# Stick-breaking attention: causal mask moved from a per-unit Pool select into the score accumulation on TensorE

A Trainium2 kernel in raw Bass, reviewed for correctness before it was run.

## The reference

~~~python
import math
import jax, jax.numpy as jnp
from jax import lax
import numpy as np
D_MODEL = 1024
BATCH = 1
SEQ = 1024
DEPTH = 2
CHUNK = 64
N_META = 16
N_A_LAYERS = DEPTH // 2
N_B_LAYERS = DEPTH - N_A_LAYERS
GDN_HEADS = 8
GDN_HEAD_DIM = 128
GDN_WIDTH = GDN_HEADS * GDN_HEAD_DIM
CONV_WIDTH = 4
SB_HEADS = 16
SB_HEAD_DIM = 64
SB_WIDTH = SB_HEADS * SB_HEAD_DIM
SB_BLOCK = 128
D_FF = -(-(8 * D_MODEL) // (3 * 256)) * 256
GDN_IN_COLS = 4 * GDN_WIDTH + 2 * GDN_HEADS
EPS = 1e-6
kernel_name = "yoco_gdn_stickbreaking_hybrid"
def rms_norm(x, g):
    xf = x.astype(jnp.float32)
    y = xf * lax.rsqrt(jnp.mean(xf * xf, axis=-1, keepdims=True) + EPS)
    return (y * g.astype(jnp.float32)).astype(x.dtype)
def l2_normalize(x):
    return x * lax.rsqrt(jnp.sum(x * x, axis=-1, keepdims=True) + EPS)
def causal_depthwise_conv(x, w):
    L = x.shape[1]
    xp = jnp.pad(x, ((0, 0), (CONV_WIDTH - 1, 0), (0, 0)))
    return sum(xp[:, i:i + L] * w[i] for i in range(CONV_WIDTH))
def gated_delta_chunked(q, k, v, g, beta):
    b, nh, L, dk = q.shape
    dv = v.shape[-1]
    n = L // CHUNK
    q = q.reshape(b, nh, n, CHUNK, dk) * (dk ** -0.5)
    k = k.reshape(b, nh, n, CHUNK, dk)
    v = v.reshape(b, nh, n, CHUNK, dv)
    g = g.reshape(b, nh, n, CHUNK)
    beta = beta.reshape(b, nh, n, CHUNK)
    G = jnp.cumsum(g, axis=-1)
    incl = jnp.tril(jnp.ones((CHUNK, CHUNK), dtype=bool))
    strict = jnp.tril(jnp.ones((CHUNK, CHUNK), dtype=bool), -1)
    diff = G[..., :, None] - G[..., None, :]
    decay = jnp.where(incl, jnp.exp(jnp.where(incl, diff, 0.0)), 0.0)
    kk = jnp.einsum('bhnid,bhnjd->bhnij', k, k)
    lower = jnp.eye(CHUNK, dtype=q.dtype) + jnp.where(strict, beta[..., :, None] * decay * kk, 0.0)
    rhs = jnp.concatenate([beta[..., None] * v, (beta * jnp.exp(G))[..., None] * k], axis=-1)
    sol = lax.linalg.triangular_solve(lower, rhs, left_side=True, lower=True, unit_diagonal=True)
    u_base = sol[..., :dv]
    w_corr = sol[..., dv:]
    attn = jnp.einsum('bhnid,bhnjd->bhnij', q, k) * decay
    q_dec = q * jnp.exp(G)[..., None]
    g_last = G[..., -1]
    k_dec = k * jnp.exp(g_last[..., None] - G)[..., None]
    def step(S, inp):
        u_b, w_c, a_c, qd, kd, gl = inp
        u = u_b - jnp.einsum('bhcd,bhde->bhce', w_c, S)
        o = jnp.einsum('bhcd,bhde->bhce', qd, S) + jnp.einsum('bhij,bhje->bhie', a_c, u)
        S = S * jnp.exp(gl)[..., None, None] + jnp.einsum('bhcd,bhce->bhde', kd, u)
        return S, o
    xs = tuple(jnp.moveaxis(t, 2, 0) for t in (u_base, w_corr, attn, q_dec, k_dec, g_last))
    S0 = jnp.zeros((b, nh, dk, dv), dtype=q.dtype)
    _, o = lax.scan(step, S0, xs)
    return jnp.moveaxis(o, 0, 2).reshape(b, nh, L, dv)
def gdn_mixer(h, w_in, conv_w, a_log, dt_bias, onorm_g, w_out):
    b, L, _ = h.shape
    proj = h @ w_in
    qkv = jax.nn.silu(causal_depthwise_conv(proj[..., :3 * GDN_WIDTH], conv_w)).astype(jnp.float32)
    gate = proj[..., 3 * GDN_WIDTH:4 * GDN_WIDTH].astype(jnp.float32)
    a_in = proj[..., 4 * GDN_WIDTH:4 * GDN_WIDTH + GDN_HEADS].astype(jnp.float32)
    b_in = proj[..., 4 * GDN_WIDTH + GDN_HEADS:].astype(jnp.float32)
    heads = lambda t: t.reshape(b, L, GDN_HEADS, GDN_HEAD_DIM).transpose(0, 2, 1, 3)
    q = l2_normalize(heads(qkv[..., :GDN_WIDTH]))
    k = l2_normalize(heads(qkv[..., GDN_WIDTH:2 * GDN_WIDTH]))
    v = heads(qkv[..., 2 * GDN_WIDTH:])
    g = (-jnp.exp(a_log.astype(jnp.float32)) * jax.nn.softplus(a_in + dt_bias.astype(jnp.float32))).transpose(0, 2, 1)
    beta = jax.nn.sigmoid(b_in).transpose(0, 2, 1)
    front = (-N_META) % CHUNK
    back = (-(front + L)) % CHUNK
    p4 = ((0, 0), (0, 0), (front, back), (0, 0))
    p3 = ((0, 0), (0, 0), (front, back))
    o = gated_delta_chunked(jnp.pad(q, p4), jnp.pad(k, p4), jnp.pad(v, p4), jnp.pad(g, p3), jnp.pad(beta, p3))
    o = o[:, :, front:front + L].transpose(0, 2, 1, 3)
    o = o * lax.rsqrt(jnp.mean(o * o, axis=-1, keepdims=True) + EPS) * onorm_g.astype(jnp.float32)
    o = o * jax.nn.silu(gate.reshape(b, L, GDN_HEADS, GDN_HEAD_DIM))
    return o.reshape(b, L, GDN_WIDTH).astype(h.dtype) @ w_out
def shared_kv(h, norm_g, w_kv):
    b, L, _ = h.shape
    kv = (rms_norm(h, norm_g) @ w_kv).astype(jnp.float32).reshape(b, L, 2, SB_HEADS, SB_HEAD_DIM)
    return kv[:, :, 0].transpose(0, 2, 1, 3), kv[:, :, 1].transpose(0, 2, 1, 3)
def sb_mixer(h, k_sh, v_sh, w_q, w_o):
    b, L, _ = h.shape
    q = (h @ w_q).astype(jnp.float32).reshape(b, L, SB_HEADS, SB_HEAD_DIM).transpose(0, 2, 1, 3)
    pad = (-L) % SB_BLOCK
    Lp = L + pad
    p4 = ((0, 0), (0, 0), (0, pad), (0, 0))
    q, k, v = jnp.pad(q, p4), jnp.pad(k_sh, p4), jnp.pad(v_sh, p4)
    nb = Lp // SB_BLOCK
    q_blocks = q.reshape(b, SB_HEADS, nb, SB_BLOCK, SB_HEAD_DIM).transpose(2, 0, 1, 3, 4)
    key_pos = jnp.arange(Lp)
    scale = SB_HEAD_DIM ** -0.5
    def one_block(args):
        q_blk, blk = args
        q_pos = blk * SB_BLOCK + jnp.arange(SB_BLOCK)
        visible = key_pos[None, :] < q_pos[:, None]
        z = jnp.einsum('bhqd,bhkd->bhqk', q_blk, k) * scale
        log_beta = jax.nn.log_sigmoid(z)
        log_keep = jnp.where(visible, log_beta - z, 0.0)
        log_w = log_beta + lax.cumsum(log_keep, axis=3, reverse=True) - log_keep
        w = jnp.where(visible, jnp.exp(log_w), 0.0)
        return jnp.einsum('bhqk,bhkd->bhqd', w, v)
    o = lax.map(one_block, (q_blocks, jnp.arange(nb)))
    o = o.transpose(1, 2, 0, 3, 4).reshape(b, SB_HEADS, Lp, SB_HEAD_DIM)[:, :, :L]
    o = o.transpose(0, 2, 1, 3).reshape(b, L, SB_WIDTH).astype(h.dtype)
    return o @ w_o
def swiglu(h, w_gate_up, w_down):
    gu = h @ w_gate_up
    return (jax.nn.silu(gu[..., :D_FF]) * gu[..., D_FF:]) @ w_down
def setup_inputs(seed: int = 0) -> dict:
    key = jax.random.key(seed)
    ks = jax.random.split(key, 20)
    f32 = jnp.float32
    dense = lambda k, shape, fan_in: jax.random.normal(k, shape, f32) * (fan_in ** -0.5)
    gain = lambda k, shape: 1.0 + 0.02 * jax.random.normal(k, shape, f32)
    dt = jnp.exp(jax.random.uniform(ks[5], (N_A_LAYERS, GDN_HEADS), f32, math.log(1e-3), math.log(1e-1)))
    return {
        "x": jax.random.normal(ks[0], (BATCH, SEQ, D_MODEL), f32),
        "meta_tokens": jax.random.normal(ks[1], (N_META, D_MODEL), f32),
        "gdn_norm_g": gain(ks[2], (N_A_LAYERS, D_MODEL)),
        "gdn_w_in": dense(ks[3], (N_A_LAYERS, D_MODEL, GDN_IN_COLS), D_MODEL),
        "gdn_conv_w": dense(ks[4], (N_A_LAYERS, CONV_WIDTH, 3 * GDN_WIDTH), CONV_WIDTH),
        "gdn_a_log": jnp.log(jax.random.uniform(ks[6], (N_A_LAYERS, GDN_HEADS), f32, 1.0, 16.0)),
        "gdn_dt_bias": dt + jnp.log(-jnp.expm1(-dt)),
        "gdn_onorm_g": gain(ks[7], (N_A_LAYERS, GDN_HEAD_DIM)),
        "gdn_w_out": dense(ks[8], (N_A_LAYERS, GDN_WIDTH, D_MODEL), GDN_WIDTH),
        "kv_norm_g": gain(ks[9], (D_MODEL,)),
        "w_kv": dense(ks[10], (D_MODEL, 2 * SB_WIDTH), D_MODEL),
        "sb_norm_g": gain(ks[11], (N_B_LAYERS, D_MODEL)),
        "sb_w_q": dense(ks[12], (N_B_LAYERS, D_MODEL, SB_WIDTH), D_MODEL),
        "sb_w_o": dense(ks[13], (N_B_LAYERS, SB_WIDTH, D_MODEL), SB_WIDTH),
        "ffn_norm_g": gain(ks[14], (DEPTH, D_MODEL)),
        "ffn_w_gate_up": dense(ks[15], (DEPTH, D_MODEL, 2 * D_FF), D_MODEL),
        "ffn_w_down": dense(ks[16], (DEPTH, D_FF, D_MODEL), D_FF),
        "final_norm_g": gain(ks[17], (D_MODEL,)),
    }
def reference(x, meta_tokens, gdn_norm_g, gdn_w_in, gdn_conv_w, gdn_a_log, gdn_dt_bias,
              gdn_onorm_g, gdn_w_out, kv_norm_g, w_kv, sb_norm_g, sb_w_q, sb_w_o,
              ffn_norm_g, ffn_w_gate_up, ffn_w_down, final_norm_g):
    b = x.shape[0]
    meta = jnp.broadcast_to(meta_tokens.astype(x.dtype)[None], (b, N_META, D_MODEL))
    h = jnp.concatenate([meta, x], axis=1)
    k_sh = None
    v_sh = None
    for layer in range(DEPTH):
        if layer < N_A_LAYERS:
            h = h + gdn_mixer(rms_norm(h, gdn_norm_g[layer]), gdn_w_in[layer], gdn_conv_w[layer],
                              gdn_a_log[layer], gdn_dt_bias[layer], gdn_onorm_g[layer], gdn_w_out[layer])
        else:
            j = layer - N_A_LAYERS
            h = h + sb_mixer(rms_norm(h, sb_norm_g[j]), k_sh, v_sh, sb_w_q[j], sb_w_o[j])
        h = h + swiglu(rms_norm(h, ffn_norm_g[layer]), ffn_w_gate_up[layer], ffn_w_down[layer])
        if layer == N_A_LAYERS - 1:
            k_sh, v_sh = shared_kv(h, kv_norm_g, w_kv)
    return rms_norm(h, final_norm_g)[:, N_META:]
_drawn_inputs = setup_inputs
def setup_inputs(seed=0):
    import zlib
    import numpy as np
    out = dict(_drawn_inputs(seed))
    spreads = {}
    factors = {'gdn_onorm_g': 4.438,
     'kv_norm_g': 5.395,
     'sb_norm_g': 8.0,
     'ffn_norm_g': 3.021,
     'final_norm_g': 2.872}
    for name, (base, spread) in spreads.items():
        noise = np.random.default_rng([zlib.crc32(name.encode()), seed]).standard_normal(out[name].shape)
        drawn = base * np.exp(spread * noise) if base else spread * noise
        out[name] = __import__('jax').numpy.asarray(drawn.astype(out[name].dtype))
    for name, factor in factors.items():
        out[name] = (out[name] * factor).astype(out[name].dtype)
    return out
~~~

## The kernel before

This version passed the check below.

Parts that the change does not touch are left out, as marked.

~~~python
import concourse.bass as bass
from concourse import mybir
from contextlib import ExitStack
F32 = mybir.dt.float32
F32R = mybir.dt.float32r
BF16 = mybir.dt.bfloat16
ALU = mybir.AluOpType
ACT = mybir.ActivationFunctionType
D = 1024
KT = D // 128
SEQ = 1024
META = 16
L = SEQ + META
GH, GD = 8, 128
FF = 2816
EPS = 1e-6
C = 104
NC = L // C
HG = 4
GW = HG * C
LEVELS = 7
BELOW = [(2, 4, 26, 2), (4, 8, 13, 4), (8, 16, 6, 8), (16, 32, 3, 16), (32, 40, 2, 32)]
WIDTH = [52, 52, 48, 48, 64]
TXW = 2 * C + 256
NEG = -1e30
LOG_EXP = "natural_log_exp_and_others"
QB = SEQ // 128
PAIRS = 8
ALL_CH = [(0, 348), (348, 346), (694, 346)]
SEQ_CH = [(META, 512), (META + 512, 512)]
SEQ_NCH = [(META + 256 * i, 256) for i in range(4)]
FG = FF // 256
# ... lines 33 to 42 left out
P_IN = Phase(32, 4, ALL_CH, None)
P_GO = Phase(8, 4, ALL_CH, P_IN)
P_KV = Phase(16, 4, ALL_CH, P_GO)
P_Q = Phase(8, 4, SEQ_CH, P_KV)
P_O = Phase(8, 4, SEQ_CH, P_Q)
TAKEN0 = {P_IN: 6, P_GO: 102, P_KV: 126, P_Q: 174, P_O: 190}
SMALL = 15
OUT_BANK = [4, 6, 0, 2, 4, 6, 0, 2]
# ... lines 51 to 54 left out
CONSTS = 3 + sum(3 if w > 1 << v else 1 for v in range(LEVELS) for _, _, w in level_blocks(1 << v))
UNITS = [(h, i) for big in (7, 6, 5, 4) for h in range(2) for i in (big, 7 - big)]
NU = len(UNITS)
TURNS = [[(0, 1)], [(0, 2)], [(0, 3)], [(0, 3), (3, 1)], [(0, 4), (4, 1)], [(0, 4), (4, 2)], [(0, 4), (4, 3)],
         [(0, 3), (3, 3), (6, 2)]]
V_PARTS = [(0, 4), (4, 4), (8, 1)]
V_SLOT = {9: 0, 10: 1, 11: 2}
# ... lines 62 to 75 left out
TURN_NO = turn_numbers()
def last_turn(U):
    return TURN_NO["P", U, len(TURNS[UNITS[U % NU][1]]) - 1]
def z_place(U):
    u = U % NU
    n = META + 128 * (UNITS[u][1] + 1)
# ... lines 82 to 86 left out
X_OF = [0, 4, 1, 2, 5, 3, 6]
GP = 2 * FG
DOWN_K = [(0, 4), (4, 4), (8, 3)]
NP = GP + 4 * len(DOWN_K)
RING = (4, 5)
STEPS = [(p, i) for i in (0, 2, 6, 1, 3, 4, 5) for p in range(2)] + [(p, i) for p in range(2, GP) for i in range(7)]
# ... lines 93 to 95 left out
STEP_NO = {s: n for n, s in enumerate(STEPS)}
RAW_DONE = [max(STEP_NO[p, i] for i in range(7) if i != 5) for p in range(NP)]
REFILL_ORDER = [0, 1, 2, 3, 4, 6, 5]
BLOCKS = [(0, 0), (1, 0), (1, 1), (0, 1)]
KEPT = {0: 0, 1: 1, 6: 2, 3: 3, 2: 4, 5: 5, 4: 6}
# ... lines 101 to 106 left out
ADDS = [(p, i, w, r) for p, i in STEPS for w, r in adds(p, i)]
READ_FROM = [max([e + 1 for e in range(a) if ADDS[e][0] == v[0] and ADDS[e][2] == v[3]], default=0) for a, v in enumerate(ADDS)]
FIRST_ADD = {s: min([a for a, v in enumerate(ADDS) if v[:2] == s], default=None) for s in STEPS}
READ_OUT = [max([a + 1 for a, v in enumerate(ADDS) if STEP_NO[v[:2]] <= n], default=0) for n in range(len(STEPS))]
COMPLETE = {(p, b): max(a + 1 for a, v in enumerate(ADDS) if v[0] == p and v[2] == b) for p in range(NP) for b in BLOCKS}
COMPLETE_STEP = {(p, b): max(STEP_NO[v[:2]] for v in ADDS if v[0] == p and v[2] == b) for p in range(NP) for b in BLOCKS}
GATE_STEP = {k: 8 if k == (0, (0, 0)) else COMPLETE_STEP[k] for k in COMPLETE_STEP if k[0] < GP and k[0] % 2 == 0}
FINISH_AT = {}
# ... lines 115 to 123 left out
SUM_AT = {}
# ... lines 125 to 130 left out
SUM_NO = {s: n for n, s in enumerate([(0, 5), (0, 3), (1, 5), (1, 3), (0, 1), (1, 1), (0, 6), (1, 6)]
                                     + [s for n in sorted(SUM_AT) for s in SUM_AT[n]])}
INTO_NO = {s: n for n, s in enumerate([s for n in sorted(FINISH_AT) for s in FINISH_AT[n] if s[0] >= GP])}
TILE_ORDER = [0, 1, 2, 3, 4, 5, 7, 6]
# ... lines 135 to 148 left out
Y_AT = {len(STEPS) - 5: [0, 1], len(STEPS) - 3: [2, 3], len(STEPS) - 2: [4, 5]}
REFILL_AT = {STEP_NO[GP + 4 * c, 0] + (-3, -1, 1, 2, 4, 5, 7)[o]: (c, i) for c in range(len(DOWN_K)) for o, i in enumerate(REFILL_ORDER)}
def trunk(nc, x, meta_tokens, gdn_norm_g, gdn_w_in, gdn_conv_w, gdn_a_log, gdn_dt_bias, gdn_onorm_g,
# ... lines 152 to 154 left out
    s_in = nc.dram_tensor("s_in", (NC, 128, 32 * C), F32).ap()
    s_kh = nc.dram_tensor("s_kh", (8, 128, L), F32).ap()
    s_kl = nc.dram_tensor("s_kl", (8, 128, L), F32).ap()
    s_dv = nc.dram_tensor("s_dv", (8, 128, L), F32).ap()
    s_g = nc.dram_tensor("s_g", (NC, 8, C), F32).ap()
    s_r = nc.dram_tensor("s_r", (NC, 16, C), F32).ap()
    s_a = [nc.dram_tensor(f"s_a{i}", (FG, 7, 128, n // 2), F32).ap() for i, n in ((0, L), (1, SEQ))]
    s_qh = nc.dram_tensor("s_qh", (8, 128, SEQ), F32).ap()
    s_ql = nc.dram_tensor("s_ql", (8, 128, SEQ), F32).ap()
# ... lines 164 to 173 left out
    with ctx:
        def sem(name):
            return ctx.enter_context(nc.semaphore(name))
        def keep(name, shape, dt=F32):
            return ctx.enter_context(nc.sbuf_tensor(name, shape, dt))
# ... lines 179 to 183 left out
        CONV, GN, ON, KVN, SBN, FN, FIN = 0, 96, 104, 105, 113, 121, 137
# ... lines 185 to 232 left out
        for m in mills:
            with ExitStack() as a:
                def ff(name, shape, dt=F32):
                    return a.enter_context(nc.sbuf_tensor(f"{name}_{m.layer}", shape, dt))
                def operand(q):
                    with ExitStack() as b:
                        m.QP[q] = b.enter_context(nc.sbuf_tensor(f"QP{q}_{m.layer}", [128, 4, 2, m.hn], F32R))
                    with ExitStack() as b:
                        m.QF[q] = b.enter_context(nc.sbuf_tensor(f"QF{q}_{m.layer}", [128, 4, 2, m.hn], F32))
                    ff(f"q_space{q}", [128, 8 * m.hn])
                if m.layer:
                    fsq1 = ff("operand_pad", [128, 32])
                    with ExitStack() as b:
                        fo1 = b.enter_context(nc.sbuf_tensor("fo1", [128, QB, D], F32))
# ... lines 247 to 252 left out
                with ExitStack() as b:
                    m.QL3 = b.enter_context(nc.sbuf_tensor(f"QL3_{m.layer}", [128, 4, m.hn], F32R))
# ... lines 255 to 268 left out
                if m.layer:
                    m.sums = [m.sg[:, 0, 1, :], m.sg[:, 1, 1, :]]
                    m.sum_of = m.sums
                    with ExitStack() as b:
                        m.square = b.enter_context(nc.sbuf_tensor("sqt1", [128, m.hn], F32))
# ... lines 274 to 280 left out
        with ExitStack() as a:
            a.enter_context(nc.sbuf_tensor("y_pad", [128, 19168], F32))
            YB = a.enter_context(nc.sbuf_tensor("YB", [128, 2, 2, L], F32R))
            kraw, kWL, kWH = [None] * 4, [None] * 4, [None] * 4
            def kv_slot(s):
                with ExitStack() as b:
                    kraw[s] = b.enter_context(nc.sbuf_tensor(f"kraw{s}", [128, D], F32))
                kWL[s] = a.enter_context(nc.sbuf_tensor(f"kWL{s}", [128, D], F32R))
                kWH[s] = a.enter_context(nc.sbuf_tensor(f"kWH{s}", [128, D], F32R))
            kv_slot(0)
            kv_slot(1)
            a.enter_context(nc.sbuf_tensor("k_pad", [128, 64], F32))
            YA = a.enter_context(nc.sbuf_tensor("YA", [128, 6, 2, L], F32R))
# ... lines 294 to 299 left out
        with ExitStack() as a:
            def over_x(name, shape, dt=F32):
                return a.enter_context(nc.sbuf_tensor(name, shape, dt))
            with ExitStack() as b:
                xin = b.enter_context(nc.sbuf_tensor("xin", [128, 9, D], F32))
                prow = b.enter_context(nc.sbuf_tensor("prow", [128, 128], F32))
                prow2 = b.enter_context(nc.sbuf_tensor("prow2", [24, 128], F32))
                sqx = b.enter_context(nc.sbuf_tensor("sqx", [128, D], F32))
            with ExitStack() as b:
                b.enter_context(nc.sbuf_tensor("xpad", [128, KT, L], F32))
                obuf = b.enter_context(nc.sbuf_tensor("obuf", [128, 2, L], F32))
                with ExitStack() as e:
                    cin = e.enter_context(nc.sbuf_tensor("cin", [128, L + 3], F32))
                lastH = b.enter_context(nc.sbuf_tensor("lastH", [128, D], F32R))
                b.enter_context(nc.sbuf_tensor("cin_pad", [128, L + 3 - D], F32))
                cac = b.enter_context(nc.sbuf_tensor("cac", [128, L], F32))
                rsA = b.enter_context(nc.sbuf_tensor("rsA", [128, L], F32))
                with ExitStack() as e:
                    abT = e.enter_context(nc.sbuf_tensor("abT", [128, L], F32))
                lastL = b.enter_context(nc.sbuf_tensor("lastL", [128, D], F32R))
                b.enter_context(nc.sbuf_tensor("abT_pad", [128, L - D], F32))
                alog = b.enter_context(nc.sbuf_tensor("alog", [C, 8], F32))
                dtb = b.enter_context(nc.sbuf_tensor("dtb", [C, 8], F32))
                t80 = [b.enter_context(nc.sbuf_tensor(f"t80_{i}", [C, NC, 8], F32)) for i in range(3)]
                gts = b.enter_context(nc.sbuf_tensor("gts", [C, NC, 8], F32))
                gT = b.enter_context(nc.sbuf_tensor("gT", [8 * NC, C], F32))
            with ExitStack() as b:
                raw45 = [b.enter_context(nc.sbuf_tensor(f"raw{s}", [128, D], F32)) for s in (4, 5)]
# ... lines 328 to 331 left out
            AH = over_x("AH", [128, 2, L], F32R)
            AL = over_x("AL", [128, 2, L], F32R)
            with ExitStack() as b:
                b.enter_context(nc.sbuf_tensor("sqb_pad", [128, 64], F32))
                sqb = b.enter_context(nc.sbuf_tensor("sqb", [128, 2, KT, 348], F32))
        with ExitStack() as a:
            def att_x(name, shape, dt=F32):
                return a.enter_context(nc.sbuf_tensor(name, shape, dt))
# ... lines 340 to 349 left out
        with ExitStack() as a:
            def head_only(name, shape):
                return a.enter_context(nc.sbuf_tensor(name, shape, F32))
            with ExitStack() as b:
                qk2 = b.enter_context(nc.sbuf_tensor("qk2", [128, L], F32))
                sel = b.enter_context(nc.sbuf_tensor("sel", [128, 16, 32], F32))
                selE = b.enter_context(nc.sbuf_tensor("selE", [128, 32], F32))
                rT = b.enter_context(nc.sbuf_tensor("rT", [128, L // 4], F32))
# ... lines 358 to 360 left out
            EG = [head_only(f"EG{g}", [128, GW]) for g in range(2)]
            rB = head_only("rB", [128, 16, C])
            head_only("rpad0", [128, 8, C])
            KQ = [head_only(f"KQ{g}", [128, HG, 2, C]) for g in range(2)]
            onx = head_only("onx", [128, KT, L])
        XH = keep("XH", [128, KT, L], F32R)
        XL = keep("XL", [128, KT, L], F32R)
        with ExitStack() as a:
            rs = a.enter_context(nc.sbuf_tensor("rs", [128, L], F32))
            sqa = a.enter_context(nc.sbuf_tensor("sqa", [128, L], F32))
            sqt = a.enter_context(nc.sbuf_tensor("sqt", [128, 512], F32))
        with ExitStack() as a:
            def gdn_const(name, shape, dt=F32):
                return a.enter_context(nc.sbuf_tensor(name, shape, dt))
# ... lines 375 to 386 left out
        with ExitStack() as a:
            def att(name, shape, dt=F32):
                return a.enter_context(nc.sbuf_tensor(name, shape, dt))
            def key_query(tag):
                return ([att(f"KL{tag}{i}", [128, L], F32R) for i in range(2)],
                        [att(f"KH{tag}{i}", [128, L], F32R) for i in range(2)],
                        [att(f"QS{tag}{i}", [128, SEQ], F32R) for i in range(2)])
            oT = att("oT", [128, SEQ])
            att("rpad", [128, 16])
            PB = [att("PB0", [128, 1152]), None]
            bias = att("bias", [128, PAIRS, 2, 8])
            att("epad", [128, 400 - 16 * PAIRS])
            set_e = key_query("e")
            Psm = [att("PS0", [128, 640]), None]
            PTb = [att("PTb0", [128, 1056]), None]
            att("tpad", [128, 288])
            set_o = key_query("o")
            dvT1 = att("dvT1", [128, L])
            dV12 = [att(f"dV{i}", [128, 9, 256]) for i in range(2)]
            PB[1] = att("PB1", [128, 1152])
            Psm[1] = att("PS1", [128, 640])
            PTb[1] = att("PTb1", [128, 1056])
            PTs = [att(f"PTs{i}", [128, 544]) for i in range(2)]
        gpad = keep("gpad", [128, 2 * L + 512])
        with ExitStack() as a:
            def core(name, shape, dt=F32):
                return a.enter_context(nc.sbuf_tensor(name, shape, dt))
# ... lines 414 to 422 left out
            LT = pair("LT", [C, 5 * 256 + 160])
# ... lines 424 to 432 left out
            M = pair("M", [C, GW])
            TX = pair("TX", [128, TXW])
            X5 = pair("X5", [C, 256])
            MB = pair("MB", [C, 256])
            Ru = pair("Ru", [C, 512])
            S = pair("S", [128, 512])
# ... lines 439 to 442 left out
        with ExitStack() as a:
            raw = [a.enter_context(nc.sbuf_tensor(f"raw{s}", [128, D], F32)) for s in range(4)] + raw45
        WL = [keep(f"WL{s}", [128, D], F32R) for s in range(4)] + WL45
        WH = [keep(f"WH{s}", [128, D], F32R) for s in range(4)] + WH45
        raw, WL, WH = raw + kraw, WL + kWL, WH + kWH
        raw, WL, WH = raw + raw[3:4], WL + [lastL], WH + [lastH]
        YH = keep("YH", [128, KT, L], F32R)
        YL = keep("YL", [128, KT, L], F32R)
        PS = ctx.enter_context(nc.psum_tensor("PS", [128, 8, 512], F32))
# ... lines 452 to 472 left out
        SQ_END, R_END = 43, 7
# ... lines 474 to 527 left out
        PARTS = [2] * 8 + [1] * 8 + [2] * 8
# ... lines 529 to 532 left out
        def dV_of(j):
            return dV12[j % 2] if j else dV0
        def P_of(U):
            return (PB, Psm)[U % 2][U // 2 % 2]
        def PT_of(U):
# ... lines 538 to 547 left out
        TILES = [(0, META, 8)] + [(META + 128 * t, 128, t) for t in range(8)]
        IN_JOBS = [(h, 2) for h in range(GH)] + [(h, s) for h in range(GH) for s in range(2)] + [(h, 3) for h in range(GH)]
        QKV = 3 * GH
        IN_PLACE = [8 * (1, 0, 2, 3)[s] + h for h, s in IN_JOBS]
        NORMED = range(GH, QKV)
        NORM_JOB = QKV + 1
        LAST = len(IN_JOBS) - 1
        LAST_BANK = [3, 1, 3]
        LAST_SLOT = 10
        GO_ORDER = [(0, 0), (1, 0), (0, 1), (1, 1), (2, 0), (2, 1), (3, 0), (3, 1), (0, 2), (1, 2), (2, 2), (3, 2)] + [(l, ch) for l in range(4, 8) for ch in range(3)]
        GO_BANK = [6, 7, 2, 3, 0, 1, 6, 7, 4, 5] + [i % 6 for i in range(8, 10)] + [i % 6 for i in range(12, 24)]
        GO_PREV = [max([v for v in range(i) if GO_BANK[v] == GO_BANK[i]], default=-1) for i in range(24)]
        PLACE = {P_GO: {lc: i for i, lc in enumerate(GO_ORDER)},
                 P_O: {(l, ch): 2 * l + ch for l in range(8) for ch in range(2)}}
        X_GROUP = [0, 0, 1, 1, 2, 2, 2, 3, 3]
        ON_POOL = (2, 4, 6, 8)
        OPENED = {(0, 0): 1, (1, 0): 2, (0, 1): 3, (1, 1): 4, (0, 2): 5, (1, 2): 6}
        Y_NEED = [(3, 1), (4, 3), (5, 4)]
        @block.sync
        def _(sp):
# ... lines 568 to 630 left out
            for g in range(2):
                sp.wait_ge(cs["up"][g], NC - 1)
                sp.wait_ge(cs["r"][g], NC - 1)
                sp.wait_ge(cs["att"][g], NC)
                sp.wait_ge(cs["op"][g], NC - 1)
                sp.wait_ge(cs["sp"][g], NC - 1)
# ... lines 637 to 645 left out
            def raw_pair(m, p):
                if p < GP:
                    g, up = divmod(p, 2)
                    c0 = FF * up + 256 * g
                    sp.dma_start(m.RAW[p % 2][:, :, :], w_gu[m.layer][:, :, c0:c0 + 256]).then_inc(m.f_raw[p % 2][0], 16)
                else:
                    c, j = divmod(p - GP, 4)
# ... lines 653 to 711 left out
            def load_pair(j):
                KL, KH, QS = keys_of(j)
                for b in range(2):
                    head = slice(64 * b, 64 * b + 64)
                    for half in range(2):
                        rows = slice(64 * half, 64 * half + 64)
                        sp.dma_start(KL[b][rows, :].bitcast(F32), s_kl[j, head]).then_inc(t_load[b], 16)
                        sp.dma_start(QS[b][rows, :].bitcast(F32), (s_qh, s_ql)[half][j, head]).then_inc(t_load[b], 16)
                        sp.dma_start(KH[b][rows, :].bitcast(F32), s_kh[j, head]).then_inc(t_load[b], 16)
            def load_v(j):
                sp.dma_start(dvT_of(j)[:, :], s_dv[j]).then_inc(t_vload, 16)
# ... lines 723 to 730 left out
            for j in range(1, PAIRS):
# ... lines 732 to 735 left out
                if j > 1:
                    sp.wait_ge(t_z, NU * (j - 1))
                for b in range(2):
                    sp.wait_ge(t_load[b], 96 * j)
                load_pair(j)
            sp.wait_ge(t_z, NU * (PAIRS - 1))
            for l in range(4):
                weight(P_O, l)
# ... lines 744 to 758 left out
        def _(pool):
            pool.memset(ones[:, :], 1.0).then_inc(cst, 1)
            pool.memset(ident[:, :], 0.0).then_inc(cst, 1)
            pool.memset(negm[:, :], 0.0).then_inc(cst, 1)
            pool.memset(tri[:, :], 1.0).then_inc(cst, 1)
# ... lines 764 to 975 left out
                pool.wait_ge(t_lo, l + 1)
                if l // 8 != 1:
                    pool.dma_start((s_kh, None, s_qh)[l // 8][m], partH[b][:, 0:n].bitcast(F32)).then_inc(stored[b], 16)
                    pool.dma_start((s_kl, None, s_ql)[l // 8][m], partL[b][:, 0:n].bitcast(F32)).then_inc(stored[b], 16)
                else:
                    pool.dma_start(s_dv[m], partL[b][:, :].bitcast(F32)).then_inc(stored[b], 16)
            def unseen(unit):
                n = z_place(unit)[1]
                last = P_of(unit)[:, n - 128:n]
                pool.wait_ge(t_kp, unit + 1)
                pool.affine_select(out=last, in_=last, compare_op=ALU.is_ge, fill=1.0, base=-1,
                                   pattern=[[-1, 128]], channel_multiplier=1).then_inc(t_km, 1)
            for l in range(23):
                if l == 22:
                    unseen(0)
                    unseen(1)
                    pool.wait_ge(mm_chunk, P_O.mm0)
                    for h in range(2):
                        pool.memset(PTb[h][:, 1024:1056], 0.0).then_inc(t_zero, 1)
                        pool.memset(PTs[h][:, 512:544], 0.0).then_inc(t_zero, 1)
                    unseen(2)
                store(l)
                if l == 19:
                    pool.memset(dV0[:, 0:8, 64:192], 0.0).then_inc(t_zero, 1)
                    pool.memset(dV0[:, 8, :], 0.0).then_inc(t_zero, 1)
            for unit, d in zip((3, 4), dV12):
                unseen(unit)
                pool.memset(d[:, 0:8, 64:192], 0.0).then_inc(t_zero, 1)
                pool.memset(d[:, 8, :], 0.0).then_inc(t_zero, 1)
            store(23)
            for unit in range(5, PAIRS * NU):
                unseen(unit)
            mill(mills[1])
        @block.scalar
        def _(act):
            def hi(s, count):
                act.wait_ge(raw_in[s], count)
                act.activation(WH[s][:, :], raw[s][:, :], ACT.Copy).then_inc(w_hi, 1)
# ... lines 1014 to 1357 left out
            def kept_first(U):
                z0, c1 = z_place(U)[0], z_pieces(U)[-1][0]
                act.wait_ge(t_za, U // 2 + 1)
                if U > 3:
                    act.wait_ge(t_tr, last_turn(U - 4) + 1)
                act.activation(P_of(U)[:, 0:c1], PSf[:, z0:z0 + c1], ACT.Sigmoid, scale=-0.125)
            def kept(U):
                z0, n = z_place(U)
                c0 = 0 if U % 2 else z_pieces(U)[-1][0]
                act.wait_ge(t_z, U + 1)
                if U % 2 and U > 3:
                    act.wait_ge(t_tr, last_turn(U - 4) + 1)
                act.activation(P_of(U)[:, c0:n], PSf[:, z0 + c0:z0 + n], ACT.Sigmoid, scale=-0.125).then_inc(t_kp, 1)
            def take_turned(U, g):
                k0, nb = TURNS[UNITS[U % NU][1]][g]
                n = TURN_NO["P", U, g]
                act.wait_ge(t_tr, n + 1)
# ... lines 1375 to 1380 left out
            def take_values(j, g):
# ... lines 1382 to 1386 left out
                if j > 2:
                    act.wait_ge(t_pv, NU // 2 * (j - 1))
                act.activation(dV_of(j)[0:rows, k0:k0 + nb, :].rearrange("p k (q c) -> p k q c", c=64)[:, :, 0:4:3, :],
                               PS[0:rows, 4 + n % 2, 0:128 * nb].rearrange("p (k q c) -> p k q c", q=2, c=64),
# ... lines 1391 to 1397 left out
            def taken_early(U):
                j, u = divmod(U - 1, NU)
                return 0 < U < PAIRS * NU and U % 4 == 2 and len(TURNS[UNITS[u][1]]) == 1 and (u not in V_SLOT or j == PAIRS - 1)
            for l in range(23):
                if l == 22:
                    take_values(0, 0)
                    take_values(0, 1)
                high_part(l)
                if l < 20:
                    hi_scaled(6 + l % 4, 32 + l + 5)
            take_values(0, 2)
            kept_first(0)
            kept(0)
            kept(1)
            act.wait_ge(mm_chunk, P_O.mm0)
            kept_first(2)
            kept(2)
            for unit in range(PAIRS * NU):
                j, u = divmod(unit, NU)
                parts = len(TURNS[UNITS[u][1]])
                ahead_one = unit + 3 < PAIRS * NU
                if unit == 2:
                    high_part(23)
# ... lines 1421 to 1430 left out
                else:
# ... lines 1432 to 1436 left out
                    for g in range(2, parts):
                        take_turned(unit, g)
                if j < PAIRS - 1:
                    if u in V_SLOT:
                        take_values(j + 1, V_SLOT[u])
# ... lines 1442 to 1448 left out
            def result(ch):
                act.wait_ge(t_ot, 4 * PAIRS - 2 * ch)
                act.activation(XH[:, PAIRS - 1, META + 512 * ch:META + 512 * ch + 512], oT[:, 512 * ch:512 * ch + 512],
                               ACT.Copy).then_inc(t_oh, 1)
# ... lines 1453 to 1456 left out
            for t in range(QB):
                b = OUT_BANK[t]
                act.wait_ge(x_tr, 20 + t + 1)
                act.activation(fo1[:, t, :], PSf[:, 512 * b:512 * b + D], ACT.Square, accum_out=fsq1[:, t:t + 1]).then_inc(sq_r, 1)
                if t % 2:
                    act.wait_ge(sq_r, SQ_END + t + 1)
# ... lines 1463 to 1466 left out
        def _(dve):
# ... lines 1468 to 1500 left out
            dve.sem_inc(y_lo, len(ON_POOL))
            dve.tensor_tensor(pick[:, :], ident[:, 0:16], ident[:, 32:48], ALU.add).then_inc(p_cp, 1)
            dve.wait_ge(p_cp, 3)
            dve.tensor_tensor(pick[:, :], pick[:, :], ident[:, 64:80], ALU.add).then_inc(p_cp, 1)
            dve.wait_ge(ab_in, 16)
            dve.tensor_tensor(wab[:, :, 0:16], wab[:, :, 0:16], pvec[:, GN:GN + KT].unsqueeze(2).broadcast_to([128, KT, 16]),
                              ALU.mult).then_inc(ab_h, 1)
            dve.wait_ge(p_cp, 4)
            dve.tensor_tensor(pick[:, :], pick[:, :], ident[:, 96:112], ALU.add).then_inc(p_cp, 1)
            gain(3, GN, 16)
            for i in (1, 2, 3, 4, 5, 6, 7, 8, 0):
# ... lines 1512 to 1515 left out
                if i == 0:
                    dve.wait_ge(x_rb, 8)
                dve.tensor_scalar(rdiag[:, b, :], ident[:, :], rcol[:, i:i + 1], None, ALU.mult).then_inc(x_dg, 1)
            dve.memset(cin[:, 0:3], 0.0).then_inc(p_cp, 1)
            lo(2, 3)
# ... lines 1521 to 1554 left out
            def first_differences(h, g):
                dve.wait_ge(c_gb, 16 * (h + 1))
                if h:
                    dve.wait_ge(cs["att"][g], h)
                    dve.wait_ge(cs["kd"][g], h)
                for i in range(HG):
# ... lines 1561 to 1623 left out
            def scores(h, g):
# ... lines 1625 to 1636 left out
                dve.tensor_tensor(attn[p][g][:, :].rearrange("p (b h j) -> p b h j", b=2, h=2),
                                  PS[0:C, b0:b0 + 2, 0:GW].rearrange("p b (h w j) -> p b h w j", h=2, w=2)[:, :, :, 1, :],
                                  dec[g][:, :].rearrange("p (b h j) -> p b h j", b=2, h=2), ALU.mult).then_inc(cs["att"][g], 1)
            def keys(h, g):
                dve.wait_ge(cs["tr"][g], h + 1)
# ... lines 1642 to 1646 left out
            def first_m(h, g):
# ... lines 1648 to 1651 left out
                dve.tensor_tensor(split(by_head(MB[g][:, :])[:, :, 0:52], 0), lower(ps3, 0),
                                  lower(ident[0:C, 0:C], 0).unsqueeze(1).broadcast_to([C, HG, 26, 2]), ALU.add).then_inc(cs["mh"][g], 1)
                dve.tensor_tensor(by_head(M[g][:, :]), ps3,
                                  ident[0:C, 0:C].unsqueeze(1).broadcast_to([C, HG, C]), ALU.add).then_inc(cs["u"][g], 1)
            def add_u(c, v, g):
                dve.wait_ge(cs["xu"][g], 6 * c + v + 1)
# ... lines 1658 to 1919 left out
                dve.wait_ge(sq_r, SQ0[P_KV] + ch + 1)
                for i, w in enumerate((4, 2, 1)):
                    dve.wait_ge(acc_r, a + i)
                    dve.tensor_tensor(sqb[:, b, 0:w, 0:n], sqb[:, b, 0:w, 0:n], sqb[:, b, w:2 * w, 0:n], ALU.add).then_inc(acc_r, 1)
            def scan(U):
                n = z_place(U)[1]
                dve.wait_ge(t_km, U + 1)
                P = P_of(U)[:, 0:n][:, ::-1]
                dve.tensor_tensor_scan(P, P, P, 1.0, ALU.mult, ALU.bypass).then_inc(t_p, 1)
            def low_part(l):
                m, b, n = l % 8, l % 2, L if l < 16 else SEQ
                x = obuf[:, b, 0:n]
                if l > 1:
# ... lines 1933 to 1980 left out
            def outputs(j, ch):
                dve.wait_ge(t_pv, NU // 2 * j + 8 - ch)
                if j:
                    dve.wait_ge(t_ol, j)
# ... lines 1985 to 2003 left out
            for ch in (1, 0):
                outputs(PAIRS - 1, ch)
                dve.wait_ge(t_oh, PAIRS + 1 - ch)
                cols = slice(META + 512 * ch, META + 512 * ch + 512)
                dve.tensor_tensor(XL[:, PAIRS - 1, cols], oT[:, 512 * ch:512 * ch + 512], XH[:, PAIRS - 1, cols].bitcast(F32),
# ... lines 2009 to 2013 left out
        def _(pe):
# ... lines 2015 to 2048 left out
            def spread_r(i):
# ... lines 2050 to 2052 left out
                if i == 0:
                    pe.wait_ge(x_r, 2)
                pe.matmul(PS[:, 6 if i < 5 else 7, c0:c0 + n], ones[:, :], rdiag[:, i % 2, 0:n], start=True, stop=True).then_inc(x_rb, 1)
            def decay_products(ch):
                t0, n = ALL_CH[ch]
# ... lines 2058 to 2070 left out
            pe.wait_ge(p_in, 16 * 7)
            pe.transpose(PS[:, 0, 0:121], prow[0:121, :], ident[0:121, 0:121]).then_inc(x_tr, 1)
            pe.transpose(PS[:, 1, 0:24], prow2[:, :], ident[0:24, 0:24]).then_inc(x_tr, 1)
            turn_in(2)
            turn_in(3)
# ... lines 2076 to 2123 left out
            pe.matmul(PS[0:C, 7, 0:8 * NC], tri[:, :], gts[:, :, :].rearrange("p c h -> p (c h)"), start=True, stop=True)
            pe.matmul(PS[0:8 * NC, 6, 0:C], gts[:, :, :].rearrange("p c h -> p (c h)"), tri[:, :], start=True, stop=True).then_inc(sml, 1)
            def last_chunk(ch):
                t0, n = ALL_CH[ch]
# ... lines 2128 to 2139 left out
            def key_products(h, g):
# ... lines 2141 to 2149 left out
                if h == 1 and g == 1:
                    pe.wait_ge(cs["att"][1], 1)
                if h > 1 and g == 0:
                    pe.wait_ge(cs["snew"][0], h - 1)
# ... lines 2154 to 2161 left out
            def turned(h, g):
# ... lines 2163 to 2166 left out
                else:
                    pe.wait_ge(cs["att"][0], h + 1)
                    pe.wait_ge(c_loadv, 16 * (h + 1))
                for i in range(HG):
# ... lines 2171 to 2229 left out
            def from_state(t, g):
# ... lines 2231 to 2233 left out
                else:
                    pe.wait_ge(c_s0, 6)
                pe.wait_ge(cs["att"][1], min(t + 2, NC))
                if t == NC - 1:
                    pe.wait_ge(cs["orn"][g], 2 * t - 1)
# ... lines 2239 to 2247 left out
            def outputs(t, g):
                pe.wait_ge(cs["us"][g], t + 1)
                pe.wait_ge(cs["qk"][g], 2 * t + 2)
                pe.wait_ge(cs["att"][g], t + 1)
                for i in range(HG):
                    y = PS[:, 4 + g, i * C:(i + 1) * C]
# ... lines 2254 to 2264 left out
            def output_sums(t, g):
                pe.wait_ge(cs["oc"][g], 2 * t + 2)
                pe.matmul(PS[:, 4 + g, 0:GW], ones[:, :], osq[g][:, :], start=True, stop=True).then_inc(cs["oss"][g], 1)
            def go_chunk(l, ch):
                t0, n = ALL_CH[ch]
# ... lines 2270 to 2386 left out
            def mill(m):
                ph = m.before
                def product(n):
# ... lines 2390 to 2397 left out
                    for k in range(kn):
# ... lines 2399 to 2404 left out
                        for w, x, first, last in ((wl, xh, k == 0, False), (wh, xl, False, False), (wh, xh, False, k == kn - 1)):
                            if m.halves == 1:
                                done = pe.matmul(acc, w, x, start=first, stop=last)
                            else:
                                pe.matmul(acc[:, 0, :], w, x[:, 0, :], start=first, stop=last)
                                done = pe.matmul(acc[:, 1, :], w, x[:, 1, :], start=first, stop=last)
                    done.then_inc(m.f_mm[0], 1)
                def drained(n):
# ... lines 2413 to 2420 left out
                def half_total(h):
                    pe.wait_ge(acc_r, ACC0[ph] + ph.nch * 7 - (0 if m.layer == 0 or h else 1))
                    if m.layer:
                        pe.matmul(m.total(h), ones[:, :], m.sum_of[h], start=True, stop=True).then_inc(ss_r, 1)
                    else:
                        pe.wait_ge(*drained(h))
                        for s in range(2):
                            done = pe.matmul(m.total(h)[:, s, :], ones[:, :], m.parts(m.sum_of[h])[:, s, :], start=True, stop=True)
                        done.then_inc(ss_r, 1)
                for n in range(len(STEPS)):
# ... lines 2431 to 2437 left out
            def scores(U):
                j, u = divmod(U, NU)
                h, i = UNITS[u]
                KL, KH, QS = keys_of(j)
                z0, n = z_place(U)
                q = QS[h][:, 128 * i:128 * i + 128]
                if u in (0, 2):
                    pe.wait_ge(t_load[u // 2], 96 * (j + 1))
                if U > 1:
                    pe.wait_ge(t_kp, U - 1 if u else U)
                pieces = z_pieces(U)
                for k, (c0, c1) in enumerate(pieces):
                    z = PSf[:, z0 + c0:z0 + c1]
                    pe.matmul(z, q, KL[h][:, c0:c1], start=True, stop=False)
                    m = pe.matmul(z, q, KH[h][:, c0:c1], start=False, stop=True)
                    if U % 2 == 0 and k == len(pieces) - 2:
                        m.then_inc(t_za, 1)
                m.then_inc(t_z, 1)
            def turn_values(j, g):
                k0, nb = V_PARTS[g]
                n = TURN_NO["V", j, g]
                pe.wait_ge(t_vload, 16 * (j + 1))
                if n > 1:
                    pe.wait_ge(t_ca, n - 1)
                else:
                    pe.wait_ge(taken, TAKEN0[P_Q] + 2 * (P_Q.jobs - 2))
                for k in range(nb):
                    rn = META if g == 2 else 128
                    m = pe.transpose(PS[0:rn, 4 + n % 2, 128 * k:128 * k + 128],
                                     dvT_of(j)[:, 128 * (k0 + k):128 * (k0 + k) + rn], ident[:, :])
                m.then_inc(t_tr, 1)
            def turn(U, g):
                i = UNITS[U % NU][1]
                k0, nb = TURNS[i][g]
                n = TURN_NO["P", U, g]
# ... lines 2473 to 2476 left out
                P = P_of(U)
                for k in range(nb):
                    m = pe.transpose(PS[:, 4 + n % 2, 128 * k:128 * k + 128], P[:, 128 * (k0 + k):128 * (k0 + k) + 128], ident[:, :])
                if n == last_turn(U):
                    m = pe.transpose(PS[:, 4 + n % 2, 128 * nb:128 * nb + 128], P[:, 128 * (i + 1):128 * (i + 2)], ident[:, :])
                m.then_inc(t_tr, 1)
            def weigh(U):
                j, u = divmod(U, NU)
                i = UNITS[u][1]
                V, P, r0 = dV_of(j), (PT_of(U - 2), PT_of(U)), tail_of(U)
                bank, c0 = 6 + i // 4, 128 * (i % 4)
                pe.wait_ge(t_ca, last_turn(U) + 1)
                if u < 4 and j:
                    pe.wait_ge(t_ot, 4 * j - 2 + 2 * (u % 2))
                for k in range(i + 1):
                    for h in range(2):
                        pe.matmul(PS[64 * h:64 * h + 64, bank, c0:c0 + 128], V[:, k, 192 * h:192 * h + 64],
                                  P[h][:, 128 * k:128 * k + 128], start=(k == 0), stop=False, tile_position=(0, 64 * h))
                for h in range(2):
                    m = pe.matmul(PS[64 * h:64 * h + 64, bank, c0 + 96:c0 + 128], V[:, i + 1, 192 * h:192 * h + 64],
                                  P[h][:, r0:r0 + 32], start=False, stop=True, tile_position=(0, 64 * h))
                m.then_inc(t_pv, 1)
            def slot(U):
# ... lines 2500 to 2512 left out
            def project():
# ... lines 2514 to 2519 left out
                def total_kv(ch):
                    n = ALL_CH[ch][1]
                    pe.wait_ge(acc_r, ACC0[P_KV] + 3 * ch + 3)
                    if ch == 2:
                        pe.wait_ge(ssln, R0[P_KV] + 1)
                    pe.matmul(PS[:, 6 + ch % 2, 0:n], ones[:, :], sqb[:, ch % 2, 0, 0:n], start=True, stop=True).then_inc(ss_r, 1)
                for l in range(P_KV.jobs + P_Q.jobs):
                    ph, m = (P_KV, l) if l < P_KV.jobs else (P_Q, l - P_KV.jobs)
# ... lines 2528 to 2584 left out
            weigh(PAIRS * NU - 1)
            pe.wait_ge(t_ol, PAIRS - 1)
            for l in range(P_O.jobs):
                pe.wait_ge(w_lo, P_O.job0 + l + 1)
# ... lines 2589 to 2595 left out
_INS = ["x", "meta_tokens", "gdn_norm_g", "gdn_w_in", "gdn_conv_w", "gdn_a_log", "gdn_dt_bias", "gdn_onorm_g",
        "gdn_w_out", "kv_norm_g", "w_kv", "sb_norm_g", "sb_w_q", "sb_w_o", "ffn_norm_g", "ffn_w_gate_up",
        "ffn_w_down", "final_norm_g"]
def kernel(**inputs):
# ... lines 2600 to 2605 left out
    for name in _INS:
        a = _np.ascontiguousarray(inputs[name])
        arrays[f"in_{name}"] = a
        args.append(nc.dram_tensor(f"in_{name}", a.shape, _mybir.dt.from_np(a.dtype), kind="ExternalInput").ap())
    out = nc.dram_tensor("out_0", (1, SEQ, D), _mybir.dt.float32, kind="ExternalOutput").ap()
# ... lines 2611 to 2614 left out
~~~

## The change

The change takes Pool out of the per-unit chain from scores to sigmoid to scan. A 128 by 128 mask holding 0 for visible keys and -2^100 for unseen ones is built once, copied to float32r together with an identity, and added to the diagonal block of each score tile by one extra matmul. The sigmoid with scale -0.125 then yields exactly 1.0 for unseen keys, so the scan on VectorE can start on `t_kp` instead of waiting for Pool. The new tiles take their space out of `epad` and `tpad`, so all other addresses stay as they were.

~~~diff
--- before.py
+++ after.py
@@ -394,13 +394,16 @@
             oT = att("oT", [128, SEQ])
             att("rpad", [128, 16])
             PB = [att("PB0", [128, 1152]), None]
             bias = att("bias", [128, PAIRS, 2, 8])
-            att("epad", [128, 400 - 16 * PAIRS])
+            identR = att("identR", [128, 128], F32R)
+            att("epad", [128, 272 - 16 * PAIRS])
             set_e = key_query("e")
             Psm = [att("PS0", [128, 640]), None]
             PTb = [att("PTb0", [128, 1056]), None]
-            att("tpad", [128, 288])
+            unseenM = att("unseenM", [128, 128])
+            unseenR = att("unseenR", [128, 128], F32R)
+            att("tpad", [128, 32])
             set_o = key_query("o")
             dvT1 = att("dvT1", [128, L])
             dV12 = [att(f"dV{i}", [128, 9, 256]) for i in range(2)]
             PB[1] = att("PB1", [128, 1152])
@@ -978,34 +981,29 @@
                     pool.dma_start((s_kh, None, s_qh)[l // 8][m], partH[b][:, 0:n].bitcast(F32)).then_inc(stored[b], 16)
                     pool.dma_start((s_kl, None, s_ql)[l // 8][m], partL[b][:, 0:n].bitcast(F32)).then_inc(stored[b], 16)
                 else:
                     pool.dma_start(s_dv[m], partL[b][:, :].bitcast(F32)).then_inc(stored[b], 16)
-            def unseen(unit):
-                n = z_place(unit)[1]
-                last = P_of(unit)[:, n - 128:n]
-                pool.wait_ge(t_kp, unit + 1)
-                pool.affine_select(out=last, in_=last, compare_op=ALU.is_ge, fill=1.0, base=-1,
+            def unseen_scores():
+                pool.memset(unseenM[:, :], 0.0).then_inc(t_km, 1)
+                pool.wait_ge(t_km, 1)
+                pool.affine_select(out=unseenM[:, :], in_=unseenM[:, :], compare_op=ALU.is_ge, fill=-2.0 ** 100, base=-1,
                                    pattern=[[-1, 128]], channel_multiplier=1).then_inc(t_km, 1)
             for l in range(23):
+                if l == 20:
+                    unseen_scores()
                 if l == 22:
-                    unseen(0)
-                    unseen(1)
                     pool.wait_ge(mm_chunk, P_O.mm0)
                     for h in range(2):
                         pool.memset(PTb[h][:, 1024:1056], 0.0).then_inc(t_zero, 1)
                         pool.memset(PTs[h][:, 512:544], 0.0).then_inc(t_zero, 1)
-                    unseen(2)
                 store(l)
                 if l == 19:
                     pool.memset(dV0[:, 0:8, 64:192], 0.0).then_inc(t_zero, 1)
                     pool.memset(dV0[:, 8, :], 0.0).then_inc(t_zero, 1)
-            for unit, d in zip((3, 4), dV12):
-                unseen(unit)
+            for d in dV12:
                 pool.memset(d[:, 0:8, 64:192], 0.0).then_inc(t_zero, 1)
                 pool.memset(d[:, 8, :], 0.0).then_inc(t_zero, 1)
             store(23)
-            for unit in range(5, PAIRS * NU):
-                unseen(unit)
             mill(mills[1])
         @block.scalar
         def _(act):
             def hi(s, count):
@@ -1401,8 +1399,12 @@
             for l in range(23):
                 if l == 22:
                     take_values(0, 0)
                     take_values(0, 1)
+                if l == 21:
+                    act.wait_ge(t_km, 2)
+                    act.activation(unseenR[:, :], unseenM[:, :], ACT.Copy).then_inc(t_km, 1)
+                    act.activation(identR[:, :], ident[:, :], ACT.Copy).then_inc(t_km, 1)
                 high_part(l)
                 if l < 20:
                     hi_scaled(6 + l % 4, 32 + l + 5)
             take_values(0, 2)
@@ -1922,9 +1924,9 @@
                     dve.wait_ge(acc_r, a + i)
                     dve.tensor_tensor(sqb[:, b, 0:w, 0:n], sqb[:, b, 0:w, 0:n], sqb[:, b, w:2 * w, 0:n], ALU.add).then_inc(acc_r, 1)
             def scan(U):
                 n = z_place(U)[1]
-                dve.wait_ge(t_km, U + 1)
+                dve.wait_ge(t_kp, U + 1)
                 P = P_of(U)[:, 0:n][:, ::-1]
                 dve.tensor_tensor_scan(P, P, P, 1.0, ALU.mult, ALU.bypass).then_inc(t_p, 1)
             def low_part(l):
                 m, b, n = l % 8, l % 2, L if l < 16 else SEQ
@@ -2448,12 +2450,15 @@
                 pieces = z_pieces(U)
                 for k, (c0, c1) in enumerate(pieces):
                     z = PSf[:, z0 + c0:z0 + c1]
                     pe.matmul(z, q, KL[h][:, c0:c1], start=True, stop=False)
-                    m = pe.matmul(z, q, KH[h][:, c0:c1], start=False, stop=True)
+                    m = pe.matmul(z, q, KH[h][:, c0:c1], start=False, stop=k < len(pieces) - 1)
                     if U % 2 == 0 and k == len(pieces) - 2:
                         m.then_inc(t_za, 1)
-                m.then_inc(t_z, 1)
+                if U == 0:
+                    pe.wait_ge(t_km, 4)
+                pe.matmul(PSf[:, z0 + n - 128:z0 + n], identR[:, :], unseenR[:, :],
+                          start=False, stop=True).then_inc(t_z, 1)
             def turn_values(j, g):
                 k0, nb = V_PARTS[g]
                 n = TURN_NO["V", j, g]
                 pe.wait_ge(t_vload, 16 * (j + 1))
~~~

## The check

The check is the build for the chip, then a run in the instruction-level simulator with its race detector on. The run must end, and the outputs must be finite and agree with the reference within bounds. The ways it can end:

A. it passes
B. a data race: two accesses to the same memory (SBUF, PSUM or DRAM) that nothing orders, a PSUM bank conflict among them
C. a semaphore race: a wait that different increments can meet, or an increment or clear that is not ordered with a wait and can change what the wait sees
D. deadlock or hang: instructions wait on each other for ever, whether the build finds the cycle, the simulator stops, or the run times out
E. NaN or inf turns up in an output or on the way
F. wrong values: finite, but they differ from the reference by more than the check allows
G. a read of memory that was never written or still holds another tile's data, or an access out of bounds
H. the build refuses the kernel: no space, an operand or instruction that the hardware rules do not allow, or a check of the builder such as low-precision accumulation
I. the chip stops the program with an error

## The review, before the run

**Mask arithmetic: safe.** `base=-1, pattern=[[-1, 128]], channel_multiplier=1` keeps 0 where j < p, the strict mask of the reference. With `identR` stationary, the product is `unseenR` row for row. -2^100 is an exact power of two. Times -0.125 it becomes 2^97, whose sigmoid is 1.

**Semaphore counts: safe.** `t_km` gets 1 and 2 from Pool, then 3 and 4 from ScalarE behind `act.wait_ge(t_km, 2)`. TensorE waits for 4 once, at U == 0. `scan` now waits `t_kp >= U + 1`, and `kept` increments it after `kept_first` in the same queue. The `t_zero` increments are unchanged.

**Accumulation flags: acceptable.** The last piece stays open and the mask, on a subset of its columns, closes it. `weigh` already closes an open group with a matmul on `c0 + 96:c0 + 128` alone. The mask output must lie inside one PSUM bank and inside the last piece. `z_place` is partly hidden, so this stays a small doubt, worst for n = 1040.

**Pool running ahead.** Pool no longer paces itself on `t_kp` and reaches `mill(mills[1])` early. The `dV12` memsets remain behind `pool.wait_ge(mm_chunk, P_O.mm0)`. The mill's own waits are hidden.

**Space: sizes add up.** `epad` becomes 144 and `tpad` 32, so `set_e` and `set_o` do not move. A pad is free only within its own overlay, though, so the new tiles must be checked against the others.

**Where the tiles lie,** in floats per partition from the base where `XH` starts:
- `XH` and `XL` end at 16640. In the `att` block, `oT` + `rpad` + `PB0` + `bias` + old `epad` take 2592, `set_e` 6208, `PS0` 640 and `PTb0` 1056.
- `unseenM` is therefore 27136..27264 and `unseenR` 27264..27392. `identR` is 18960..19088.
- In the `YB` block, `y_pad` ends at 19168 and `YB` at 23328. `kWL0`, `kWH0`, `kWL1` and `kWH1` follow at 1024 each, so `kWH1` is 26400..27424.
- The bases agree. Keeping `gpad`, `WL`, `WH`, `YH` and `YL` ends at 44064. The `YB` block with `k_pad`, `YA` and two more slots of 2048 also ends at 44064.

So `unseenM` is columns 736..864 of `kWH1`, and `unseenR` is columns 864..992. `kWH1` is `WH[7]`. `identR` ends 80 floats before `YB`, at a place `sqt` held earlier, which looks harmless.

**Who still uses `WH[7]`.** `hi_scaled(6 + l % 4, 32 + l + 5)` at iteration l prepares job l + 4 in slot 6 + l % 4. Slot 7 therefore serves jobs 1, 5, ..., 17 and 21. Job 21's high weights are written at l = 17, and TensorE reads them, those columns included, until job 21's matmuls end.

**Who writes over them.** Pool runs `unseen_scores()` at `l == 20`, just after `store(19)`, whose visible wait is `pool.wait_ge(t_lo, l + 1)`, that is 20. That covers job 19's low part. `obuf` has two halves and job 21 needs the half job 19 used, so this wait cannot imply that job 21 was even drained. `pool.memset(unseenM[:, :], 0.0)` has no wait on `mm_chunk`. Nothing visible orders it after job 21's reads.

ScalarE has the same gap. It writes `unseenR` at `l == 21` before `high_part(21)`, behind `t_km` and job 20's work. The neighbouring `PTb0` memset does wait `mm_chunk` for `P_O.mm0`, as this overlay requires.

If the memset lands first, some of job 21's query weights become mask values. The race detector should object before any comparison of outputs.

**Late reuse.** `WH3` covers the same bytes in P_O. It also covers `PTb0`, which is needed until `weigh(126)`, after the last scores. That reuse looks ordered.

**Least trusted place:** the `unseenM` and `unseenR` writes at l = 20 and 21, against job 21's reads of `WH[7]`.

A 13%, B 63%, C 2%, D 3%, E 1%, F 7%, G 3%, H 7%, I 1%

Forecast: B

## The result

The version read memory that it had not written, or went out of bounds.

~~~text
RuntimeError: Attempt to read data for sbuf tensor kWH1 (id: 99) accessed memory that's potentially conflicting with
  - unseenM (line 389, 
~~~

## The repair

A later version passed the same check. Against the failing version:

~~~diff
--- before.py
+++ after.py
@@ -982,19 +982,20 @@
                     pool.dma_start((s_kl, None, s_ql)[l // 8][m], partL[b][:, 0:n].bitcast(F32)).then_inc(stored[b], 16)
                 else:
                     pool.dma_start(s_dv[m], partL[b][:, :].bitcast(F32)).then_inc(stored[b], 16)
             def unseen_scores():
                 pool.memset(unseenM[:, :], 0.0).then_inc(t_km, 1)
                 pool.wait_ge(t_km, 1)
                 pool.affine_select(out=unseenM[:, :], in_=unseenM[:, :], compare_op=ALU.is_ge, fill=-2.0 ** 100, base=-1,
                                    pattern=[[-1, 128]], channel_multiplier=1).then_inc(t_km, 1)
             for l in range(23):
-                if l == 20:
+                if l == 21:
+                    pool.wait_ge(mm_chunk, P_Q.mm0 + P_Q.nch * 6)
                     unseen_scores()
                 if l == 22:
                     pool.wait_ge(mm_chunk, P_O.mm0)
                     for h in range(2):
                         pool.memset(PTb[h][:, 1024:1056], 0.0).then_inc(t_zero, 1)
                         pool.memset(PTs[h][:, 512:544], 0.0).then_inc(t_zero, 1)
                 store(l)
                 if l == 19:
                     pool.memset(dV0[:, 0:8, 64:192], 0.0).then_inc(t_zero, 1)
~~~

## Why

**The fault.** `unseenM = att("unseenM", [128, 128])` takes its space from `tpad`, but those bytes also belong to another overlay. By the review's offsets, `unseenM` is 27136..27264 floats, and `kWH1`, which is `WH[7]`, is 26400..27424. So `unseenM` is columns 736..864 of `kWH1`, and `unseenR` is columns 864..992. The tool names `kWH1` and `unseenM`, which confirms that the two share bytes; the columns come from the count alone.

Sharing is allowed only after the last reader of `WH[7]` has finished. Pool builds the mask under `if l == 20:`. Its last visible wait before that is in `store(19)`: `pool.wait_ge(t_lo, l + 1)`, with value 20. That shows that job 19 has been drained. It says nothing of job 21.

**The order of events.**
- `hi_scaled(6 + l % 4, 32 + l + 5)` uses slot 7 at l = 1, 5, 9, 13 and 17. If iteration l prepares job l + 4, the last use is job 21, which is job 5 of P_Q because `P_KV` has 16 jobs.
- ScalarE issues that call at l = 17, ahead of `high_part(19)` in its queue. If job 19's low part follows its high part, as the names suggest, the weights are written before Pool passes `store(19)`.
- Pool then runs `pool.memset(unseenM[:, :], 0.0)` and the `affine_select`. The bytes now belong to `unseenM`.
- A read of `kWH1` follows. Its bytes belong to another tensor, so the simulator refuses it. That is case G.

Earlier users of the slot cannot be the victim. Job 17 precedes job 19 in TensorE's program order, and job 19 is already drained.

**The repair.** `pool.wait_ge(mm_chunk, P_Q.mm0 + P_Q.nch * 6)` is a cure. `P_Q` has two chunks per job, so the value counts 12 chunks past the phase's start: P_Q jobs 0 to 5, l = 16 to 21. Job 21 is the last one, and this agrees with the slot count. Jobs 22 and 23 use slots 8 and 9 and need not be waited for.

The wait puts the overwrite after job 21's matmuls, so it is a real ordering and does not merely quiet the check. ScalarE's write of `unseenR` needs no line of its own. It stands behind `act.wait_ge(t_km, 2)`, which Pool now reaches only after the new wait.

The rule was already in use next door. `PTb[h][:, 1024:1056]` for h = 0 is 27104..27136, columns 704..736 of the same `kWH1`, and that memset waits for `P_O.mm0`.

Changing `l == 20` to `l == 21` lets `store(20)` go out before Pool blocks. Mask value, extra matmul, `t_km` counts and tile layout are unchanged in the repair, and they pass.

**Not settled.** The printed message is cut off after `unseenM`, so it may name more tensors. It does not give the reading engine: TensorE's matmul is the likely reader, but the low-part computation of the weights may also read `kWH1`. Whether the new wait placed at l = 20 would have passed, or would have stalled the stores, was not run.

## On a chip

Yes, it could do harm: nothing shown makes the chip check which tensor owns the bytes, so if the memset landed first, the matmuls would use zeros or -2^100 as part of job 21's query weights and give wrong values without an error. The Trainium skill's page "Trainium Architecture — The Big Picture" says that engines run in parallel and that unsynchronised access to the same memory is a real hazard. No such wait appears in the code shown; how the timing would fall on a chip is not shown.

## The review in hindsight

The review named the cause, the two tensors, the columns and the job, but chose B; the result was G, to which it gave 3%. The deciding step was working out addresses across overlays and finding "`unseenM` is columns 736..864 of `kWH1`", then counting slot 7 to job 21.

The step that went wrong is "The race detector should object before any comparison of outputs." It set the race detector against the comparison of outputs alone and left out the simulator's refusal of a read of another tensor's bytes. `kWH1` and `unseenM` are two separately named tensors on the same bytes. In the very case the review describes, "If the memset lands first", the later read of `kWH1` finds bytes that belong to `unseenM`, and the simulator refuses such a read on the spot.

The code favoured that case. The weights are prepared on ScalarE at l = 17, while the memset's last visible wait is for job 19's low part, and the matmuls of job 21 come two jobs later. Weighing which of write, overwrite and read comes first in that chain would have moved much of the chance from B to G.

## What to carry to other kernels

When a new tile is carved out of padding, compute its address in every overlay that shares the region, since a pad is free only within its own. For each tensor found there that is in use earlier, count out the last job that reads it and look for a wait, before the first write, that implies those reads have ended; a wait that only shows an earlier job to be done does not imply it. Check the later users of the same bytes against the new tile's own last read in the same way. If the overwrite comes between another tensor's write and its read, the simulator may refuse the read as foreign data, and, as here, that may come before any race report.
